# A change to a kernel

A Trainium2 kernel in raw Bass. Each change is traced through the code before it is run; then its result is given, and at the end why.

## The inputs

From the reference program:

~~~python
D_MODEL = 1024
BATCH = 1
SEQ = 256
DEPTH = 1
HEAD_DIM = 64
ROT_DIM = HEAD_DIM // 4
ROPE_THETA = 500000.0
NORM_EPS = 1e-6
NEG_INF = -1e30
BIG = 1e30
A_HEADS = 8
A_BLOCK = 256
A_TOPK = 3
A_QBLOCK = 64
B_HEADS = 8
B_KV_HEADS = 2
B_GROUP = B_HEADS // B_KV_HEADS
CMP_LEN = 32
CMP_STRIDE = 16
CMP_HIDDEN = 256
SLC_BLOCK = 64
SLC_TOPN = 16
WINDOW = 512
B_QBLOCK = 64
PEER_HEADS = 8
PEER_NKEYS = 128
PEER_N = PEER_NKEYS * PEER_NKEYS
PEER_QDIM = 256
PEER_HALF = PEER_QDIM // 2
PEER_TOPK = 16
PEER_CHUNK = 128
A_WIDTH = A_HEADS * HEAD_DIM
B_WIDTH = B_HEADS * HEAD_DIM
B_KV_WIDTH = B_KV_HEADS * HEAD_DIM
N_BRANCH = 2
IN_COLS = 3 * A_WIDTH + B_WIDTH + 6 * B_KV_WIDTH + 3 * B_HEADS + N_BRANCH * D_MODEL
DEPTH_2 = 2
CHUNK = 64
MEM_LEN = 256
SGU_BLOCK = 128
A_GROUPS = 4
A_WIDTH_2 = D_MODEL // 2
A_GROUP_DIM = A_WIDTH_2 // A_GROUPS
POOL_WINDOWS = (2, 4, 8, 16)
B_WIDTH_2 = D_MODEL // 2
B_GROUP_DIM = B_WIDTH_2 // len(POOL_WINDOWS)
C_WIDTH = D_MODEL
CONV_K = 3
def setup_inputs(seed=0):
    out = dict(first_inputs(seed))
    for name, value in second_inputs(seed + 1).items():
        if name != "x":
            out[name + "_2"] = value
    return out
def setup_inputs(seed=0):
    import zlib
    import numpy as np
    out = dict(_drawn_inputs(seed))
    spreads = {}
    factors = {'b_merge': 3.157,
     'a_q_g': 4.745,
     'a_k_g': 4.021,
     'b_q_g': 4.045,
     'b_kc_g': 6.275,
     'b_ks_g': 5.648,
     'b_kw_g': 5.597,
     'cmp_pos_k': 4.902,
     'cmp_k_b1': 8.0,
     'cmp_k_b2': 8.0,
     'cmp_v_b1': 5.91,
     'cmp_v_b2': 3.634,
     'sgu_ln_g_2': 7.22,
     'sgu_ln_b_2': 25.642,
     'sgu_b_2': 3.167,
     'ffn_conv_b_2': 8.0,
     'pool_scale_2': 3.466}
    for name, (base, spread) in spreads.items():
        noise = np.random.default_rng([zlib.crc32(name.encode()), seed]).standard_normal(out[name].shape)
        drawn = base * np.exp(spread * noise) if base else spread * noise
        out[name] = __import__('jax').numpy.asarray(drawn.astype(out[name].dtype))
    for name, factor in factors.items():
        out[name] = (out[name] * factor).astype(out[name].dtype)
    return out
~~~

## The kernel

This version passes the check below. Parts that the changes do not touch are left out, as marked.

~~~python
from contextlib import ExitStack
import numpy as np
import concourse.bass as bass
from concourse import mybir
F32 = mybir.dt.float32
F16 = mybir.dt.float16
U32 = mybir.dt.uint32
ALU = mybir.AluOpType
ACT = mybir.ActivationFunctionType
AXX = mybir.AxisListType.X
P = 128
D = 1024
KT = D // P
T = 256
TT = T // P
NEG = -1e30
NORM_EPS = 1e-6
LN_EPS = 1e-5
ALPHA = 4.0 ** 0.25
SLOT = 2048
RING = 4
HEAD = 64
ROT = 16
QSCALE = HEAD ** -0.5
PAIRS = 4
QK_COLS = 28 * HEAD
V_A = QK_COLS
V_B = V_A + 512
PROJ = V_B + 256
NCMP, CMP_LEN, CMP_STRIDE = 15, 32, 16
CJ = CMP_LEN // 2
EXPERT_BLOCKS = 128
HALF_BLOCKS = EXPERT_BLOCKS // 2
SPARSE_A = 64
SPARSE_B = 40
SETS_B = P // SPARSE_B
SPARSE = SPARSE_A + SPARSE_B
DENSE = T - SPARSE
GROUP = 8
GROUPS = DENSE // GROUP
# ... lines 41 to 49 stand in the diff
    return m if m < U_FIRST else m + PAIRS_HALF
def v_fetch(m):
    return m + U_FIRST if m < PAIRS_HALF else m + CHUNKS
TOPK = 16
PH = 8
GSCALE = 4096.0
FT = 22
FT_TAIL = 4
FT_PAIRS = FT // 2 - FT_TAIL
FT_TILED = 4
FT_SEVEN = FT - FT_TILED
def up_bank(j):
    return 4 + 2 * (j % 2) if j < FT_TILED + 2 else 2 * (j % 2)
def turn_banks(n, i):
    if n < 2:
        return ((0, 1), (2, 3))[i] if n == 0 else ((4, 5), (0, 1))[i]
    return (0, 1) if i == 0 else (4, 5)
def conv_bank(n):
    return ((1, 2, 3), (0, 6, 7))[n // 3 % 2][n % 3]
XH = 4
XSCALE = 256.0 ** -0.5
SECTIONS = [("k0", 4), ("proj", 10), ("bc", 1), ("mgate_a", 4), ("cmp", 4), ("mgate_b", 4),
            ("v0", 4), ("merge", 4), ("w_out", 4), ("peer_q", 8), ("k1", 4), ("v1", 4),
            ("peer_u", HALF_BLOCKS), ("peer_v", HALF_BLOCKS),
            ("ab_pool", 2), ("ab_v", 2), ("ab_out", 4),
            ("q0", 4), ("o0", 4), ("ffn0", 33),
            ("c_in", 12), ("c_out", 4),
            ("q1", 4), ("o1", 4), ("ffn1", 33)]
START, SLOTS = {}, 0
for _name, _n in SECTIONS:
    START[_name] = SLOTS
    SLOTS += _n
SMALL = {}
_at = 0
for _name, _n in [("ident", P), ("causal", 2 * P), ("cmp_mask", TT * HEAD), ("any_cmp", TT),
                  ("rope_c", TT * ROT), ("rope_s", TT * ROT), ("iota", P), ("norm_g", 2 * KT),
                  ("qk_g", 5 * HEAD), ("kc_g", HEAD), ("b_merge", 16), ("pos", 2 * CJ),
                  ("cmp_b1", 4), ("cmp_b2", 2 * HEAD), ("pool_scale", 4), ("sgu_b", 4),
                  ("ffn_conv", 2 * FT * 4), ("c_conv", KT * 3), ("fold", HEAD), ("fold_b", SPARSE_B)]:
    SMALL[_name] = (_at, _n)
    _at += _n
N_SMALL = _at
FIRST = {"w_bgate": (0, KT * 24), "keys": (192, 2 * P), "cmp_w2": (448, 4 * HEAD)}
N_FIRST = 704
SECOND = {}
_at = 0
for _name, _n in [("sgu_w", 4 * P), ("pool_w", 4 * P), ("sgu_ln", 1024), ("inv_count", 4 * T),
                  ("ln", 6 * 2 * D)]:
    SECOND[_name] = (_at, _n)
    _at += _n
N_SECOND = _at
N_SECOND_EARLY = SECOND["ln"][0]
STREAM_PART = 64
assert STREAM_PART % RING == 0
# ... lines 104 to 110 left out
    def link(self, ins):
        self.inc(ins)
        self.eng.wait_ge(self.sem, self.n + self.more)
def build(nc, streams, small_d, first_d, second_d, mem_d, x_d, u_rows, v_rows, held_d, kv_scratch, out_d):
    ctx = ExitStack()
    with ctx:
        def sb(name, shape, dt=F32):
# ... lines 118 to 125 left out
        iota_ah = sb("iota_ah", [P, TOPK, PH], F16)
        stat = sb("stat", [P, 96])
        exps = sb("minus_half", [P, 16])
        mark_cell = sb("mark_cell", [P, 1])
# ... lines 130 to 134 left out
        pairs = sb("sparse_pairs", [P, 2, CHUNKS])
        dots = sb("sparse_dots", [P, 2, CHUNKS])
        H_WORDS = EXPERT_BLOCKS * DENSE
        ARENA = H_WORDS + (ROWS + 4) * D + KT * T + KT * T
        arena = sb("arena", [P, ARENA])
# ... lines 140 to 151 left out
        first = a1.take(N_FIRST)
        w_bgate = first[:, 0:192].rearrange("p (k n) -> p k n", k=KT)
        keys = first[:, 192:448].rearrange("p (s n) -> p s n", s=2)
        cmp_w2 = first[:, 448:704].rearrange("p (k m n) -> p k m n", k=2, m=2)
# ... lines 156 to 195 left out
        cand = a2.take(8 * 256).rearrange("p (h n) -> p h n", h=PH)
        pick16 = cand.rearrange("p h n -> p (h n)").bitcast(F16)[:, 0:TOPK * TOPK * PH]\
# ... lines 198 to 200 left out
        top16 = a2.take(PH * TOPK).bitcast(F16).rearrange("p (s a h) -> p s a h", s=2, a=TOPK)
        val = a2.take(PH * TOPK).rearrange("p (h k) -> p h k", h=PH)
        pos_u = a2.take(PH * TOPK).rearrange("p (h k) -> p h k", h=PH)
        digit_u = a2.take(PH * TOPK).rearrange("p (h k) -> p h k", h=PH)
        digit16 = a2.take(PH * TOPK // 2).bitcast(F16).rearrange("p (k h) -> p k h", k=TOPK)
        gate = a2.take(PH * TOPK).rearrange("p (h k) -> p h k", h=PH)
        gate_r = a2.take(2 * PH).rearrange("p (s h) -> p s h", s=2)
        gate16 = a2.take(PH * TOPK // 2)
        routed = a2.take(TT * 4 * P).rearrange("p (i j n) -> p i j n", i=TT, j=4)
        pairs_out = a2.take(2 * PAIRS_HALF).rearrange("p (s m) -> p s m", s=2)
        pairs_out_b = a2.take(2 * SETS_B * PAIRS_B).rearrange("p (s m) -> p s m", s=2)
# ... lines 212 to 214 left out
        fetched = a3.take(ROWS * D).rearrange("p (b n) -> p b n", b=ROWS)
# ... lines 216 to 221 left out
        second = a4.take(N_SECOND)
        def s2(name):
            a, n = SECOND[name]
            return second[:, a:a + n]
# ... lines 226 to 302 left out
        x_sparse_psum, x_sparse_ready = sem("x_sparse_psum"), sem("x_sparse_ready")
        pairs_staged, pairs_in = sem("pairs_staged"), sem("pairs_in")
        row_in = [sem(f"row_in_{b}") for b in range(ROWS)]
# ... lines 306 to 337 left out
        def _(sp):
            half = SLOT // 2
            sp.dma_start(ring[:, 0, 0:half], streams[0][0][:, 0:half]).then_inc(first_half_in, 16)
            sp.dma_start(ring[:, 0, half:], streams[0][0][:, half:]).then_inc(loaded[0], 16)
            for r in range(1, RING):
                sp.dma_start(ring[:, r, :], streams[0][r]).then_inc(loaded[r], 16)
            for part, stream in enumerate(streams):
# ... lines 345 to 354 left out
            for i in range(TT):
                for hf in range(2):
                    sp.wait_ge(x_ready, 12 + 2 * i + hf + 1)
                    c = slice(512 * hf, 512 * (hf + 1))
# ... lines 359 to 361 left out
        def _(pe):
# ... lines 363 to 384 left out
            def turn_tile(n, i):
# ... lines 386 to 390 left out
                for hf, bank in enumerate(turn_banks(n, i)):
# ... lines 392 to 431 left out
            def tiles_in(n, weights, banks, between=None, after=None):
                held = []
                for i in range(TT):
# ... lines 435 to 439 left out
                    for s, bank in enumerate(banks):
# ... lines 441 to 533 left out
            def scores(u):
# ... lines 535 to 539 left out
                for r in range(2):
                    rows = slice(HEAD * r, HEAD * (r + 1))
                    bank = 2 * (u % 2) + r
                    if kind == "moba":
                        ins = pe.matmul(ps[:, bank, 0:n], qkT[rows, p, i * P:(i + 1) * P],
                                        qkT[rows, 4 + p, 0:n], start=True, stop=True)
                    else:
                        ins = pe.matmul(ps[:, bank, 0:2 * n].rearrange("q (b n) -> q b n", b=2),
                                        qkT[rows, 8 + p, i * P:(i + 1) * P],
                                        qkT[rows, 12:14, 0:n], start=True, stop=True)
# ... lines 550 to 567 left out
            def values(u):
# ... lines 569 to 572 left out
                c = slice(0, P)
# ... lines 574 to 593 left out
            def fill(n):
# ... lines 595 to 607 left out
                half, i, kh = (n - 8) // 4, n // 2 % 2, n % 2
# ... lines 609 to 612 left out
                if i == 0:
                    fill_slots[kh] = slot("v0", 2 * half + kh)
# ... lines 615 to 666 left out
            def sparse_rows():
                pe.wait_ge(pq_ready, 4)
                for k in range(KT):
                    for r in range(2):
                        pe.matmul(ps[HEAD * r:HEAD * (r + 1), k // 4, (k % 4) * P:(k % 4 + 1) * P],
                                  xT[:, k, T - SPARSE_A:T], ident, start=True, stop=True)
# ... lines 673 to 678 left out
            for h in range(4, PH):
# ... lines 680 to 683 left out
            pe.wait_ge(x_sparse_ready, 1)
# ... lines 685 to 691 left out
            key_scores(PH - 1)
# ... lines 693 to 696 left out
            for half in range(2):
                v1_slots = [slot("v1", 2 * half + kh) for kh in range(2)]
                for i in range(TT):
                    pe.wait_ge(xkv_ready, 8 + 4 + 2 * half + i - 1)
# ... lines 701 to 714 left out
            def up_block(w, o, n, first=False):
                if not first:
# ... lines 717 to 729 left out
            def gates(q, b, hf, first=False):
                pe.wait_ge(e_ready, q + 1)
                if not first:
# ... lines 733 to 738 left out
            def up_turn(m, blocks, n0, turns, first=False):
                for o in range(blocks):
                    if o % 2 == 0:
                        w = place_wait(base_u + (n0 + o) // 2, turns)
                    up_block(w, o, m * blocks + n0 + o, first and o < 2)
            up_turn(0, 8, 0, 0, first=True)
# ... lines 745 to 747 left out
            for n, i in enumerate(TILES):
                pe.wait_ge(routed_ready, n + 1)
                for j in range(4):
                    ins = pe.transpose(ps[:, 2 + n, j * P:(j + 1) * P], routed[:, i, j, :], ident)
# ... lines 752 to 754 left out
            def mixed(hf):
                g = 0
                for o in range(HALF_BLOCKS):
# ... lines 758 to 764 left out
                    while g < GROUPS and g * (HALF_BLOCKS - 2) <= o * GROUPS:
                        gates(hf * GROUPS + g, (hf * GROUPS + g) % 2, hf, first=(hf == 0 and g < 2))
# ... lines 767 to 823 left out
            for k in range(KT):
                for part, (name, n) in enumerate((("fold", SPARSE_A), ("fold_b", SPARSE_B))):
                    c = (k % 2) * T + (T - SPARSE_A, DENSE)[part]
# ... lines 827 to 985 left out
        def _(act):
            half = KT * T // 2
            act.dma_start(mem_raw[:, 0:half], mem_d[:, 0:half]).then_inc(mem_half_in, 16)
            act.dma_start(mem_raw[:, half:], mem_d[:, half:]).then_inc(mem_in, 16)
# ... lines 990 to 992 left out
            act.dma_start(first, first_d).then_inc(first_in, 16)
# ... lines 994 to 1066 left out
            def fill_copy(n):
# ... lines 1068 to 1072 left out
                half, i = (n - 8) // 4, n // 2 % 2
                if i == 0:
                    act.wait_ge(v_psum, half + 1)
                else:
                    act.wait_ge(slot_done, START["v0"] + 2 * half + 2)
                act.copy(v0_stage[:, i, half * 512:(half + 1) * 512], ps[:, 6, :]).then_inc(xkv_ready, 1)
# ... lines 1079 to 1099 left out
            for h in (2, 3):
                keys_copy(h - 2)
                query_copy(h)
            keys_copy(2)
            act.wait_ge(x_sparse_psum, 1)
            for q in range(4):
                ins = act.copy(x_sparse[:, q // 2, (q % 2) * 512:(q % 2 + 1) * 512], ps[:, q, :])
            ins.then_inc(x_sparse_ready, 1)
            for h in range(4, PH):
                query_copy(h)
                keys_copy(h - 1)
            for q in range(4):
                act.wait_ge(xres_T_psum, q + 1)
                act.copy(xres_T[:, 2 * q:2 * q + 2, :].rearrange("p k t -> p (k t)"), ps[:, q, :])\
                    .then_inc(xres_T_ready, 1)
            keys_copy(PH - 1)
            def gate_exponentials(n):
                act.wait_ge(gate_shift, n + 1)
                g = gate.rearrange("p h k -> p (h k)")
                act.activation(g, g, ACT.Exp).then_inc(gate_exp, 1)
            def spill_second(n, source):
                act.wait_ge(xkv_ready, 4 * (n + 1))
                if n == 3:
                    act.wait_ge(kv1_spilled, 16)
                act.dma_start(kv_scratch[1][:, (n - 2) * KT * T:(n - 1) * KT * T], source).then_inc(kv1_spilled, 16)
            for c in range(4):
                act.wait_ge(slot_done, START["k1"] + c + 1)
                act.copy(k1_stage[:, 2 * c:2 * c + 2, :].rearrange("p k t -> p (k t)"), ps[:, 4 + c % 2, :])\
                    .then_inc(xkv_ready, 1)
                if c == 2:
                    gate_exponentials(0)
            spill_second(2, yT.rearrange("p k t -> p (k t)"))
            for half in range(2):
                for i in range(TT):
                    if i == 0:
                        act.wait_ge(v_psum, 2 + half + 1)
                    else:
                        act.wait_ge(slot_done, START["v1"] + 2 * half + 2)
                    act.copy(v1_stage[:, i, half * 512:(half + 1) * 512], ps[:, 4 + i, :]).then_inc(xkv_ready, 1)
            spill_second(3, mT.rearrange("p k t -> p (k t)"))
            def expert_act(n, b, m):
                if b == 0:
                    act.wait_ge(expert_psum, m + 1)
                else:
                    act.wait_ge(slot_done, m + (START["peer_u"] + 1))
                act.activation(H[:, n, :], ps[:, b, 0:DENSE], ACT.Gelu_apprx_tanh).then_inc(expert_gelu, 1)
            at = 12
            with act.Fori(0, at) as n:
                for b in range(2):
                    expert_act(n * 2 + b, b, n)
            gate_exponentials(1)
            act.wait_ge(kv1_spilled, 32)
            with act.Fori(at, HALF_BLOCKS // 2) as n:
# ... lines 1153 to 1159 stand in the diff
            for c, dots_wanted, done in ((slice(0, PAIRS_HALF), PAIRS_HALF, dot_gelu),
                                         (slice(PAIRS_HALF, CHUNKS), CHUNKS, dot_gelu_b)):
                act.wait_ge(dot_ready, dots_wanted)
                act.activation(dots[:, 1, c], dots[:, 0, c], ACT.Gelu_apprx_tanh).then_inc(done, 1)
            act.wait_ge(slot_done, HELD_FREE)
            act.dma_start(held, held_d.rearrange("s p n -> p s n")).then_inc(held_in, 16)
            def turned(n, i):
                act.wait_ge(xt_psum, 4 * n + 2 * i + 1)
                act.copy(xT[:, 0:4, i * P:(i + 1) * P],
                         ps[:, turn_banks(n, i)[0], :].rearrange("p (k t) -> p k t", k=4)).then_inc(xT_by_act, 1)
            act.wait_ge(arena_free, 1)
            for q in range(2):
                act.wait_ge(slot_done, START["ab_pool"] + q + 1)
                act.copy(pool_a[:, 2 * q:2 * q + 2, 16:PADT],
                         ps[:, q, :].rearrange("p (g t) -> p g t", g=2)).then_inc(xb_copied, 1)
            def ab_half(c):
                if c == 0:
                    act.wait_ge(slot_done, START["ab_v"] + 2)
                else:
                    act.wait_ge(u_psum, 1)
                for i in range(TT):
                    ins = act.activation((v_sb, u_sb)[c][:, i, :], ps[:, (2, 4)[i] + c, :], ACT.Gelu_apprx_tanh)
                ins.then_inc(act_step, 1)
            ab_half(0)
            for q in range(4):
                act.wait_ge(xt_psum, 8 + q + 1)
                act.copy(xres[:, q // 2, (q % 2) * 512:(q % 2 + 1) * 512], ps[:, (6, 7, 0, 1)[q], :])\
                    .then_inc(xres_back, 1)
            ab_half(1)
            for q in range(2):
                act.wait_ge(pool_psum, q + 1)
                for g in range(2 * q, 2 * q + 2):
                    a = SMALL["pool_scale"][0] + g
                    act.activation(y2T[:, 4 + g, :], ps[:, q, (g % 2) * T:(g % 2 + 1) * T], ACT.Copy,
                                   scale=small[:, a:a + 1]).then_inc(y2_by_act, 1)
            def cross(layer):
                n = 3 + 3 * layer
                def query_copy(i, s):
                    if i == 0:
                        act.wait_ge(q_psum, 4 * layer + s + 1)
                    else:
                        act.wait_ge(slot_done, START[f"q{layer}"] + s + 1)
                    act.copy(xqT[:, 2 * s:2 * s + 2, i * P:(i + 1) * P],
                             ps[:, s, :].rearrange("p (k t) -> p k t", k=2)[:, :, i * P:(i + 1) * P])\
                        .then_inc(xq_ready, 1)
                def xexp(i, b):
                    act.wait_ge(xmax_ready, 4 * layer + 2 * i + b + 1)
                    for h in (2 * b, 2 * b + 1):
                        ins = act.activation(xprob[:, h, :], ps[:, 6 + b, (h % 2) * T:(h % 2 + 1) * T], ACT.Exp,
                                             bias=stat[:, 32 + h:33 + h], scale=XSCALE,
                                             accum_out=stat[:, 28 + h:29 + h])
                    ins.then_inc(xexp_ready, 1)
                def xturned(i):
# ... lines 1213 to 1288 left out
        def _(dve):
# ... lines 1290 to 1312 left out
            dve.tensor_copy(iota_ah[:], sm("iota")[:, 0:TOPK].unsqueeze(2).to_broadcast([P, TOPK, PH]))
# ... lines 1314 to 1384 left out
            def unit_max(u):
# ... lines 1386 to 1408 left out
                step.link(dve.memset(mark_cell[:], 0.0))
# ... lines 1410 to 1438 left out
            def compressed_keys():
# ... lines 1440 to 1442 left out
                for g in range(2):
                    rows, cols = slice(HEAD * g, HEAD * (g + 1)), slice(HEAD * g, HEAD * (g + 1))
                    dve.tensor_tensor(vc2[rows, cols], ps[rows, 5, HEAD:P], b2[rows, 1, :], ALU.add)
                link(dve.tensor_tensor(kcs[:, 1, :], kcs[:, 0, :], kcs[:, 0, :], ALU.mult))
                dve.tensor_reduce(stat[:, 40:41], kcs[:, 1, :], AXX, ALU.add).then_inc(kc_square, 1)
            def compressed_norm():
                dve.wait_ge(kc_rstd, 1)
                for g in range(2):
                    rows, cols = slice(HEAD * g, HEAD * (g + 1)), slice(HEAD * g, HEAD * (g + 1))
                    ins = dve.scalar_tensor_tensor(kc2[rows, cols], kcs[rows, 0, :], stat[rows, 41:42],
                                                   sm("kc_g")[rows, :], ALU.mult, ALU.mult)
# ... lines 1454 to 1468 left out
            for q in range(2):
                dve.wait_ge(slot_done, START["merge"] + 2 * q + 2)
                for j in range(4):
# ... lines 1472 to 1477 left out
                    dve.memset(mark_cell[:], 0.0).then_inc(merged_ready, 1)
            def add_out(i):
# ... lines 1480 to 1487 left out
                dve.memset(mark_cell[:], 0.0).then_inc(x_ready, 1)
            rms_rows(1)
            dve.wait_ge(xT_by_dve, 8)
            for k in range(KT):
                dve.memset(x_wide[:, k, SETS_B * SPARSE_B:], 0.0)
                dve.tensor_copy(x_wide[:, k, 0:SETS_B * SPARSE_B].rearrange("p (e t) -> p e t", e=SETS_B),
                                xT[:, k, DENSE:DENSE + SPARSE_B].unsqueeze(1)
                                .to_broadcast([P, SETS_B, SPARSE_B])).then_inc(x_wide_ready, 1)
            ti = top_i.bitcast(U32)
            pu = pos_u.bitcast(U32)
            du = digit_u.bitcast(U32)
            def best16(rows, src, vals, idx, between=0):
                for j in rows:
                    ins = dve.max(vals[:, j, 0:8], src[:, j, :])
                link(ins)
                row_dots(between)
                for j in rows:
                    ins = dve.max_index(idx[:, j, 0:8], vals[:, j, 0:8], src[:, j, :])
                link(ins)
                row_dots(between)
                for j in rows:
                    ins = dve.match_replace(src[:, j, :], vals[:, j, 0:8], src[:, j, :], -3e38)
                link(ins)
                row_dots(between)
                for j in rows:
                    ins = dve.max(vals[:, j, 8:16], src[:, j, :])
                link(ins)
                row_dots(between)
                for j in rows:
                    ins = dve.max_index(idx[:, j, 8:16], vals[:, j, 8:16], src[:, j, :])
                link(ins)
                row_dots(between)
            dots_done = [0]
            def row_dots(count):
                for m in range(dots_done[0], dots_done[0] + count):
                    f = u_fetch(m)
                    b = f % ROWS
                    dve.wait_ge(row_in[b], 16 * (f // ROWS + 1))
                    dve.tensor_tensor_reduce(fetched[:, b, :], fetched[:, b, :], x_sparse[:, m // PAIRS_HALF, :], 1.0, 0.0, ALU.mult, ALU.add,
                                             dots[:, 0, m:m + 1]).then_inc(dot_ready, 1)
                dots_done[0] += count
            dve.wait_ge(kv_spilled, 32)
            dve.wait_ge(iota_ready, 1)
            def candidates(heads):
                tv = top_v.rearrange("p (h s) k -> p h s k", s=2)
                c4 = cand.rearrange("p h (a b) -> p h a b", a=TOPK)
                for h in heads:
                    ins = dve.tensor_tensor(c4[:, h], tv[:, h, 0, :].unsqueeze(2).to_broadcast([P, TOPK, TOPK]),
                                            tv[:, h, 1, :].unsqueeze(1).to_broadcast([P, TOPK, TOPK]), ALU.add)
                link(ins)
            def pick(i, h0, nh, between=0):
                hs = slice(h0, h0 + nh)
                wide = [P, TOPK, TOPK, nh]
                for n in range(2):
                    ins = dve.tensor_copy(top16[:, n, :, hs], ti.rearrange("p (h s) k -> p s k h", s=2)[:, n, :, hs])
                link(ins)
                pk, d16 = pick16[:, :, :, hs], digit16[:, :, hs]
                for n in range(2):
                    if n == 0:
                        link(dve.tensor_single_scalar(du[:, hs], pu[:, hs], 4, ALU.logical_shift_right))
                    else:
                        link(dve.tensor_single_scalar(du[:, hs], pu[:, hs], 15, ALU.bitwise_and))
                    link(dve.tensor_copy(d16, du[:, hs].rearrange("p h k -> p k h")))
                    row_dots(between)
                    link(dve.tensor_tensor(pk, d16.unsqueeze(2).to_broadcast(wide),
                                           iota_ah[:, :, hs].unsqueeze(1).to_broadcast(wide), ALU.is_equal))
                    link(dve.tensor_tensor(pk, pk, top16[:, n, :, hs].unsqueeze(1).to_broadcast(wide), ALU.mult))
                    for w in (8, 4, 2):
                        link(dve.tensor_tensor(pk[:, :, 0:w], pk[:, :, 0:w], pk[:, :, w:2 * w], ALU.add))
                    link(dve.tensor_tensor(routed[:, i, n, :].rearrange("p (h k) -> p k h", h=PH)[:, :, hs],
                                           pk[:, :, 0], pk[:, :, 1], ALU.add))
# ... lines 1559 to 1564 stand in the diff
                dve.wait_ge(keys_copied, h + 1)
                best16(range(2 * h, 2 * h + 2), sc[:, 1], top_v, ti)
                candidates([h])
# ... lines 1568 to 1576 stand in the diff
                    candidates(range(PH))
                    best16(range(PH), cand, val, pu, 2)
                    shift_gates()
                    pick(i, 0, PH, 3)
                    row_dots(DOTS_ROUTING - dots_done[0])
                dve.wait_ge(gate_exp, turn_no + 1)
                link(dve.tensor_reduce(gate_r[:, 0, :], gate, AXX, ALU.add))
                link(dve.reciprocal(gate_r[:, 1, :], gate_r[:, 0, :]))
                link(dve.tensor_tensor(gate, gate, gate_r[:, 1, :].unsqueeze(2).to_broadcast([P, PH, TOPK]),
                                       ALU.mult))
# ... lines 1587 to 1600 stand in the diff
                link(dve.tensor_copy(g16, gf))
                link(dve.tensor_copy(routed[:, i, 2, :], g16))
                dve.tensor_tensor(routed[:, i, 3, :], gf, routed[:, i, 2, :], ALU.subtract)\
                    .then_inc(routed_ready, 1)
            adds_done = [0]
            def row_adds(count):
                for m in range(adds_done[0], adds_done[0] + count):
                    f, part = v_fetch(m), m // PAIRS_HALF
                    b = f % ROWS
                    dve.wait_ge(row_in[b], 16 * (f // ROWS + 1))
                    total = sparse_sum[:, part, :]
                    if m % PAIRS_HALF == 0:
                        dve.tensor_scalar(total, fetched[:, b, :], dots[:, 0, m:m + 1], None, ALU.mult)\
                            .then_inc(row_added, 1)
                    else:
                        dve.wait_ge(row_added, m)
                        dve.scalar_tensor_tensor(total, fetched[:, b, :], dots[:, 0, m:m + 1], total,
                                                 ALU.mult, ALU.add).then_inc(row_added, 1)
                adds_done[0] += count
            row_dots(DOTS_FIRST - dots_done[0])
            for n, i in enumerate(TILES):
                dve.wait_ge(routed_psum, n + 1)
                w = min(P, DENSE - i * P)
                dve.tensor_copy(sel16[:, :, i * P:i * P + w],
                                ps[:, 2 + n, :].rearrange("p (j t) -> p j t", j=4)[:, :, 0:w]).then_inc(sel_ready, 1)
            dve.wait_ge(sel_ready, 2)
            dve.wait_ge(iota_ready, 1)
            def one_hots(g, q, b, hf, first=False):
                if not first:
                    dve.wait_ge(gates_psum, q - 1)
                def key(j, n):
                    return sel16[:, j, g * GROUP:(g + 1) * GROUP].unsqueeze(2).to_broadcast([P, GROUP, n])
                def numbers(a, n):
                    return iota16[:, a:a + n].unsqueeze(1).to_broadcast([P, GROUP, n])
                dve.tensor_tensor(e2[:, b], numbers(0, P), key(1, P), ALU.is_equal)
                link(dve.tensor_tensor(e_same[:, b], numbers(hf * HEAD, HEAD), key(0, HEAD), ALU.is_equal))
                gates_of = sel16[:, 2:4, g * GROUP:(g + 1) * GROUP].unsqueeze(3).to_broadcast([P, 2, GROUP, HEAD])
                dve.tensor_tensor(e1[:, b], e_same[:, b].unsqueeze(1).to_broadcast([P, 2, GROUP, HEAD]), gates_of,
                                  ALU.mult).then_inc(e_ready, 1)
            def apply_gates(g, q, b, hf):
                dve.wait_ge(gates_psum, q + 1)
                h = H[:, hf * HALF_BLOCKS:(hf + 1) * HALF_BLOCKS, g * GROUP:(g + 1) * GROUP]
                dve.scalar_tensor_tensor(h, h, 1.0 / GSCALE, ps[:, 2 + b, :].rearrange("p (t n) -> p n t", t=GROUP),
                                         ALU.mult, ALU.mult).then_inc(gates_applied, 1)
            def weigh(c, gelu, ready):
                dve.wait_ge(gelu, 1)
                dve.tensor_tensor(dots[:, 0, c], dots[:, 1, c], pairs[:, 1, c], ALU.mult).then_inc(ready, 1)
                dve.wait_ge(ready, 1)
# ... lines 1649 to 1655 stand in the diff
                    one_hots(g, q, q % 2, hf, first=(hf == 0 and g < 2))
                    if g:
                        apply_gates(g - 1, q - 1, (q - 1) % 2, hf)
                    if hf == 0:
                        row_dots(DOTS_FIRST + (U_FIRST - DOTS_FIRST) * (g + 1) // GROUPS - dots_done[0])
                    else:
                        row_adds(48 * (g + 1) // GROUPS - adds_done[0])
                apply_gates(GROUPS - 1, (hf + 1) * GROUPS - 1, ((hf + 1) * GROUPS - 1) % 2, hf)
            row_adds(PAIRS_HALF - adds_done[0])
            row_dots(CHUNKS - dots_done[0])
            weigh(slice(PAIRS_HALF, CHUNKS), dot_gelu_b, weight_b_ready)
            row_adds(CHUNKS - LAST_ADDS - adds_done[0])
            def residual(i, q):
                c = slice(i * P, (i + 1) * P)
                dve.tensor_tensor(xT[:, 2 * q:2 * q + 2, c],
                                  ps[:, 4 + q, :].rearrange("p (k t) -> p k t", k=2)[:, :, c],
                                  xres_T[:, 2 * q:2 * q + 2, c], ALU.add).then_inc(x2_ready, 1)
            dve.wait_ge(slot_done, START["ab_pool"])
            for q in range(4):
                residual(0, q)
            row_adds(CHUNKS - adds_done[0])
            for q in range(4):
                dve.wait_ge(peer_psum, q + 1)
                residual(1, q)
            dve.wait_ge(x2_ready, 8)
            dve.memset(mark_cell[:], 0.0).then_inc(arena_free, 1)
            def turned(n, i):
                dve.wait_ge(xt_psum, 4 * n + 2 * i + 2)
                dve.tensor_copy(xT[:, 4:8, i * P:(i + 1) * P],
                                ps[:, turn_banks(n, i)[1], :].rearrange("p (k t) -> p k t", k=4))\
                    .then_inc(xT_by_dve, 1)
            dve.wait_ge(second_early_in, 16)
            dve.memset(sgu_w[HEAD:P, :, 0:HEAD], 0.0)
            for a in (pool_a, pool_b, pool_c):
                ins = dve.memset(a[:, :, 0:16], 0.0)
            ins.then_inc(pads_zero, 1)
            dve.wait_ge(pads_zero, 1)
            dve.wait_ge(xb_copied, 2)
            link(dve.tensor_tensor(pool_b[:, :, 16:PADT], pool_a[:, :, 16:PADT], pool_a[:, :, 15:PADT - 1], ALU.add))
            link(dve.tensor_tensor(pool_c[:, 1:4, 16:PADT], pool_b[:, 1:4, 16:PADT], pool_b[:, 1:4, 14:PADT - 2], ALU.add))
            link(dve.tensor_tensor(pool_b[:, 2:4, 16:PADT], pool_c[:, 2:4, 16:PADT], pool_c[:, 2:4, 12:PADT - 4], ALU.add))
            link(dve.tensor_tensor(pool_c[:, 3:4, 16:PADT], pool_b[:, 3:4, 16:PADT], pool_b[:, 3:4, 8:PADT - 8], ALU.add))
            for g, s_ in enumerate((pool_b, pool_c, pool_b, pool_c)):
                ins = dve.tensor_tensor(s_[:, g, 16:PADT], s_[:, g, 16:PADT], inv_count[:, g, :], ALU.mult)
            link(ins)
            for g, s_ in enumerate((pool_b, pool_c, pool_b, pool_c)):
                v = pool_a[:, g, 16:PADT]
                ins = dve.tensor_tensor(v, s_[:, g, 16:PADT], v, ALU.subtract)
            ins.then_inc(pooled_ready, 1)
            dve.wait_ge(act_step, 1)
            for i in range(TT):
                st = stat[:, 64 + 12 * i:70 + 12 * i]
                link(dve.bn_stats(st, v_sb[:, i, :]))
                dve.bn_aggr(stat[:, 50 + 2 * i:52 + 2 * i], st).then_inc(moments_ready, 1)
# ... lines 1710 to 1729 left out
            def layer_norm(n, done):
                if n == 0:
                    dve.wait_ge(xres_back, 4)
                for i in range(TT):
# ... lines 1734 to 1762 left out
                    for c in ((slice(0, 512), slice(512, D)) if n == 5 else (slice(0, D),)):
# ... lines 1764 to 1920 left out
                dve.memset(ag[:, b, AG - T - 2:AG - T], 0.0)
                ins = dve.memset(gpad[:, b, 0:2], 0.0)
            ins.then_inc(pads_zero, 1)
            feed_forward(0)
            link(dve.memset(cpad[:, :, 0:2], 0.0))
            for j in range(KT):
                m, o = j // 2, j % 2
                b_bank, b_t = conv_bank(3 * m + o), o
                c_bank, c_t = conv_bank(3 * m + 2 * o), 1 - o
                wa = SMALL["c_conv"][0] + 3 * j
                dve.wait_ge(c_h_copied, j + 1)
                link(dve.tensor_tensor(cpad[:, o, 2:T + 2], ps[:, c_bank, c_t * T:(c_t + 1) * T], chs[:, o, :],
                                       ALU.mult))
                link(dve.tensor_scalar(ccv[:, o, :], cpad[:, o, 0:T], small[:, wa:wa + 1], None, ALU.mult))
                for k in (1, 2):
                    link(dve.scalar_tensor_tensor(ccv[:, o, :], cpad[:, o, k:T + k], small[:, wa + k:wa + k + 1],
                                                  ccv[:, o, :], ALU.mult, ALU.add))
                dve.tensor_tensor(y2T[:, j, :], ps[:, b_bank, b_t * T:(b_t + 1) * T], ccv[:, o, :], ALU.mult)\
                    .then_inc(c_ready, 1)
            layer_norm(3, START["c_out"] + 4)
            cross(1)
            for b in range(2):
                dve.memset(ag[:, b, AG - T - 2:AG - T], 0.0)
                ins = dve.memset(gpad[:, b, 0:2], 0.0)
            ins.then_inc(pads_zero, 1)
            feed_forward(1)
        @block.gpsimd
        def _(pool):
            step = Count(pool, pool_step)
            link = step.link
            link(pool.memset(exps[:], -0.5))
            def inv_root(dst, src, n, scale, eps):
                link(pool.tensor_scalar(dst, src, scale, eps, ALU.mult, ALU.add))
                return pool.tensor_tensor(dst, dst, exps[:, 0:n], ALU.pow)
            def row_inverse(n):
                for i in range(TT):
                    c = 2 * n + i
                    pool.wait_ge(squares_ready, c + 1)
                    inv_root(stat[:, 4 + c:5 + c], stat[:, c:c + 1], 1, 1.0 / D, NORM_EPS).then_inc(rstd_ready, 1)
            row_inverse(0)
            HALF_KV = KT * T
            def spill(n, source):
                pool.wait_ge(xkv_ready, 4 * (n + 1))
                if n:
                    pool.wait_ge(kv_spilled, 16 * n)
                part = slice(HALF_KV * (n % 2), HALF_KV * (n % 2 + 1))
                pool.dma_start(kv_scratch[n // 2][:, part], source).then_inc(kv_spilled, 16)
            spill(0, mT.rearrange("p k t -> p (k t)"))
            for grp in range(4):
                n = 16 if grp < 3 else 8
                pool.wait_ge(qk_squares, grp + 1)
                inv_root(stat[:, 24:24 + n], stat[:, 8:8 + n], n, 1.0 / HEAD, NORM_EPS).then_inc(qk_rstd, 1)
            pool.wait_ge(kc_square, 1)
# ... lines 1974 to 1981 stand in the diff
                pool.indirect_dma_start(
                    fetched[:, b, :], None, table,
                    bass.IndirectOffsetOnAxis(ap=pairs[:, 0, m:m + 1].bitcast(U32), axis=0),
                    bounds_check=EXPERT_BLOCKS * P - 1, oob_is_err=True).then_inc(row_in[b], 16)
            b_first = T - SPARSE - P
            def fetch_u(m):
                fetch(u_rows, m, u_fetch(m) % ROWS)
            def fetch_v(m):
                fetch(v_rows, m, v_fetch(m) % ROWS)
            for m in range(U_FIRST):
# ... lines 1992 to 2000 stand in the diff
                            .then_inc(pairs_in, 16)
            for m in range(PAIRS_HALF):
                if m < ROWS:
                    pool.wait_ge(dot_ready, U_FIRST - ROWS + 1 + m)
                else:
                    pool.wait_ge(row_added, m - ROWS + 1)
                fetch_v(m)
            for m in range(U_FIRST, CHUNKS):
                if m < U_FIRST + ROWS:
                    pool.wait_ge(row_added, PAIRS_HALF - ROWS + 1 + m - U_FIRST)
                else:
                    pool.wait_ge(dot_ready, m - ROWS + 1)
                fetch_u(m)
            for m in range(PAIRS_HALF, CHUNKS):
                if m < PAIRS_HALF + ROWS:
                    pool.wait_ge(dot_ready, CHUNKS - ROWS + 1 + m - PAIRS_HALF)
                else:
                    pool.wait_ge(row_added, m - ROWS + 1)
                fetch_v(m)
            pool.wait_ge(arena_free, 1)
            pool.wait_ge(kv1_spilled, 32)
            def load_ln(n):
                a = N_SECOND_EARLY + 2 * D * n
                if n:
                    pool.wait_ge(second_ln_in, 16 * n)
                pool.dma_start(second[:, a:a + 2 * D], second_d[:, a:a + 2 * D]).then_inc(second_ln_in, 16)
            def load_kv(layer):
                if layer:
                    pool.wait_ge(kv_in, 16)
                pool.dma_start(kv_all[:, 4096 * layer:4096 * (layer + 1)], kv_scratch[layer]).then_inc(kv_in, 16)
            pool.dma_start(second[:, 0:N_SECOND_EARLY], second_d[:, 0:N_SECOND_EARLY]).then_inc(second_early_in, 16)
            load_ln(0)
            load_kv(0)
            def ln_inverse(k):
                for i in range(TT):
                    pool.wait_ge(moments_ready, 2 * k + i + 1)
                    inv_root(stat[:, 54 + i:55 + i], stat[:, 51 + 2 * i:52 + 2 * i], 1, 1.0, LN_EPS)\
                        .then_inc(ln_rstd, 1)
            for k in range(7):
                ln_inverse(k)
                if 1 <= k <= 5:
                    load_ln(k)
                if k == 2:
                    load_kv(1)
            pool.wait_ge(out_stored, 64)
def _slots_feature(w):
    m = w.shape[1] // 256
    return w.reshape(KT, P, m, 256).transpose(2, 1, 0, 3).reshape(m, P, SLOT)
def _slots_token(w):
    m = w.shape[1] // 512
    return w.reshape(2, 4, P, m, 512).transpose(3, 0, 2, 1, 4).reshape(2 * m, P, SLOT)
def _slots_rows(w):
    m = w.shape[0] // 256
# ... lines 2054 to 2096 left out
def _small(a):
# ... lines 2098 to 2101 left out
    row = np.arange(P)[:, None]
# ... lines 2103 to 2125 left out
    put("fold_b", np.concatenate([np.eye(SPARSE_B)] * SETS_B + [np.zeros((P - SETS_B * SPARSE_B, SPARSE_B))]))
# ... lines 2127 to 2148 left out
def kernel(**inputs):
# ... lines 2150 to 2155 left out
    arrays = {f"stream_{n}": v for n, v in enumerate(parts)} | {"small_params": _small(a), "first_params": _first(a),
# ... lines 2157 to 2169 left out
~~~

## The check

Each version is built for the chip and then run in the instruction-level simulator with its race detector on. The run must end, and the outputs must be finite and agree with the reference within bounds. A version can fail by a data race, a semaphore race, a deadlock, NaN or inf, wrong values, a read of memory that it has not written, or a refusal by the build. The simulator fills memory that was never written with NaN and refuses most reads of bytes that still belong to an earlier tile. The race detector takes semaphore waits and drains, with what follows from them, as order. Queue order serves between TensorE's matmuls and transposes, except in the row-tile case below; on another engine it does not order a compute instruction's write after an earlier compute instruction's read, whatever the distance. It also counts as data races, when nothing orders them, two engines on one PSUM bank and 32-partition quadrant, reads included; two matmuls from different row tiles of one tiling mode into one bank and quadrant; and two Pool instructions in which different Q7 cores both read or both write the same 16 partitions, the cores being counted from each operand's start partition. A wait on an engine's compute instruction covers its earlier compute instructions. Most reads of SBUF or PSUM bytes last written under another tensor's name are refused, padding included.

## Change 1, to the kernel above

~~~diff
--- before.py
+++ after.py
@@ -41,9 +41,12 @@
 PAIRS_HALF = 64
 PAIRS_B = -(-P // SETS_B)
 CHUNKS = PAIRS_HALF + PAIRS_B
+PH_LATE = 4
+DOTS_HEAD = 2
+DOTS_EARLY = DOTS_HEAD * PH_LATE
 DOTS_ROUTING = 30
 DOTS_FIRST = 50
-LAST_ADDS = 21
+LAST_ADDS = 28
 ROWS = 7
 U_FIRST = 96
 def u_fetch(m):
@@ -1153,7 +1156,7 @@
                 for b in range(2):
                     expert_act(n * 2 + b, b, n)
             act.wait_ge(sel_ready, 2)
-            act.wait_ge(pairs_in, 16 * (1 + SETS_B))
+            act.wait_ge(pairs_in, 16 * (3 + SETS_B))
             with act.Fori(HALF_BLOCKS // 2, EXPERT_BLOCKS // 2) as n:
                 for b in range(2):
                     expert_act(n * 2 + b, b, n)
@@ -1559,6 +1562,17 @@
             def shift_gates():
                 dve.tensor_tensor(gate, val, val[:, :, 0:1].to_broadcast([P, PH, TOPK]), ALU.subtract)\
                     .then_inc(gate_shift, 1)
+            def stage_rows(half):
+                link(dve.memset(mark_cell[:], 0.0))
+                rows, c = slice(P - SPARSE_A, P), slice(half * PAIRS_HALF // 2, (half + 1) * PAIRS_HALF // 2)
+                first, second = (routed[rows, 1, n, half * PAIRS_HALF:(half + 1) * PAIRS_HALF]
+                                 .rearrange("p (m r) -> p r m", r=2) for n in range(2))
+                for r, dst in enumerate((pairs, pairs_out)):
+                    ins = dve.scalar_tensor_tensor(dst[rows, 0, c].bitcast(U32), first[:, r], float(P), second[:, r],
+                                                   ALU.mult, ALU.add)
+                ins.then_inc(pairs_staged, 1)
+                if half == 0:
+                    dve.wait_ge(x_sparse_ready, 1)
             dve.memset(pairs_out_b[0:P // 2, :, P:], 0.0)
             dve.memset(pairs[3 * P // 4:P, :, PAIRS_HALF:], 0.0)
             for h in range(PH):
@@ -1568,9 +1582,11 @@
                 best16([h], cand, val, pu)
                 if h == PH - 1:
                     shift_gates()
+                if h >= PH - PH_LATE:
+                    row_dots(DOTS_HEAD)
                 if h % 4 == 3:
                     pick(1, h - 3, 4)
-            dve.wait_ge(x_sparse_ready, 1)
+                    stage_rows(h // 4)
             for turn_no, i in enumerate(TILES):
                 if turn_no:
                     best16(range(16), sc[:, i], top_v, ti, 2)
@@ -1587,14 +1603,12 @@
                 gf = gate.rearrange("p h k -> p (h k)")
                 if i == 1:
                     up_rows, b_rows = slice(P - SPARSE_A, P), slice(0, P // 2)
-                    for dst, rows, h0, n in ((pairs, up_rows, 0, PAIRS_HALF),
-                                             (pairs_out, up_rows, PAIRS_HALF, PAIRS_HALF),
-                                             (pairs_out_b, b_rows, 0, P)):
-                        dve.scalar_tensor_tensor(dst[rows, 0, 0:n].bitcast(U32), routed[rows, 1, 0, h0:h0 + n],
-                                                 float(P), routed[rows, 1, 1, h0:h0 + n],
-                                                 ALU.mult, ALU.add)
-                        dve.tensor_copy(dst[rows, 1, 0:n], gf[rows, h0:h0 + n])\
-                            .then_inc(pairs_staged, 1)
+                    gates_of = gf[up_rows].rearrange("p (m r) -> p r m", r=2)
+                    for r, dst in enumerate((pairs, pairs_out)):
+                        dve.tensor_copy(dst[up_rows, 1, 0:PAIRS_HALF], gates_of[:, r])
+                    dve.scalar_tensor_tensor(pairs_out_b[b_rows, 0, 0:P].bitcast(U32), routed[b_rows, 1, 0, :],
+                                             float(P), routed[b_rows, 1, 1, :], ALU.mult, ALU.add)
+                    dve.tensor_copy(pairs_out_b[b_rows, 1, 0:P], gf[b_rows]).then_inc(pairs_staged, 1)
                     dve.wait_ge(pairs_staged, 3)
                 g16 = gate16.bitcast(F16)
                 link(dve.tensor_scalar(gf, gf, GSCALE, None, ALU.mult))
@@ -1649,7 +1663,7 @@
             for hf in range(2):
                 dve.wait_ge(expert_gelu, HALF_BLOCKS * (hf + 1))
                 if hf:
-                    dve.wait_ge(pairs_in, 16 * (1 + SETS_B))
+                    dve.wait_ge(pairs_in, 16 * (3 + SETS_B))
                     weigh(slice(0, PAIRS_HALF), dot_gelu, weight_ready)
                 for g in range(GROUPS):
                     q = hf * GROUPS + g
@@ -1974,8 +1988,11 @@
             inv_root(stat[:, 41:42], stat[:, 40:41], 1, 1.0 / HEAD, NORM_EPS).then_inc(kc_rstd, 1)
             spill(1, kv_stage[:, HALF_KV:])
             row_inverse(1)
-            pool.wait_ge(pairs_staged, 3)
-            pool.dma_start(pairs[0:SPARSE_A, :, 0:PAIRS_HALF], pairs_out[SPARSE_A:P]).then_inc(pairs_in, 16)
+            def rows_of(half):
+                c = slice(half * PAIRS_HALF // 2, (half + 1) * PAIRS_HALF // 2)
+                pool.wait_ge(pairs_staged, half + 1)
+                pool.dma_start(pairs[0:SPARSE_A, 0, c], pairs_out[SPARSE_A:P, 0, c]).then_inc(pairs_in, 16)
+            rows_of(0)
             pool.wait_ge(pairs_in, 16)
             pool.wait_ge(kv_spilled, 32)
             def fetch(table, m, b):
@@ -1992,9 +2009,14 @@
                 if m >= ROWS:
                     pool.wait_ge(dot_ready, m - ROWS + 1)
                 if m == PAIRS_HALF:
-                    pool.wait_ge(pairs_in, 16 * (1 + SETS_B))
+                    pool.wait_ge(pairs_in, 16 * (3 + SETS_B))
                 fetch_u(m)
-                if m == 3:
+                if m == ROWS + DOTS_EARLY - 1:
+                    rows_of(1)
+                    pool.wait_ge(pairs_in, 32)
+                if m == ROWS + DOTS_EARLY + 1:
+                    pool.wait_ge(pairs_staged, 3)
+                    pool.dma_start(pairs[0:SPARSE_A, 1, 0:PAIRS_HALF], pairs_out[SPARSE_A:P, 1]).then_inc(pairs_in, 16)
                     for e in range(SETS_B):
                         pool.dma_start(pairs[SPARSE_B * e:SPARSE_B * (e + 1), :, PAIRS_HALF:],
                                        pairs_out_b[b_first:b_first + SPARSE_B, :, PAIRS_B * e:PAIRS_B * (e + 1)])\
~~~

### Trace

1. The hunks, in order.
- Constants: PH_LATE = 4, DOTS_HEAD = 2, DOTS_EARLY = 8; LAST_ADDS goes from 21 to 28.
- ACT: the `pairs_in` wait goes from 16*(1+SETS_B) to 16*(3+SETS_B).
- DVE: new `stage_rows(half)` writes row numbers into `pairs` and `pairs_out`, increments `pairs_staged`, and for half 0 waits on `x_sparse_ready`.
- DVE head loop: `row_dots(2)` for h = 4..7; `stage_rows` after each `pick(1, h - 3, 4)`; the old `x_sparse_ready` wait is gone.
- DVE, i == 1: gates copied with stride 2; `pairs_out_b` staged; one increment.
- DVE `weigh`: the new `pairs_in` total.
- Pool: `rows_of(0)` before the fetches; `rows_of(1)` after fetch 14; gate and B-set DMAs after fetch 16; the total at m == 64.

2. Values first: SETS_B = 128//40 = 3, PAIRS_B = 43, CHUNKS = 107, ROWS = 7, U_FIRST = 96. Does the even/odd split pair rows and gates alike? In `stage_rows`, column c = 32*half + m' takes entry 64*half + 2m' + r, so column m is entry 2m + r. The gate view `"p (m r) -> p r m"` gives column m entry 2m + r as well. Both halves of the entries are still covered once, by r = 0 in `pairs` and r = 1 in `pairs_out`.

3. Counts of `pairs_staged`: `stage_rows(0)` gives 1, `stage_rows(1)` gives 2, the last tensor_copy gives 3. All are on DVE, and a wait covers the earlier instructions. Pool waits for 1, 2, 3. `dve.wait_ge(pairs_staged, 3)` also covers the reads of `gf` before `tensor_scalar(gf, gf, ...)` rewrites it. The counts agree.

4. Counts of `pairs_in`: `rows_of(0)` 16, `rows_of(1)` 32, gates 48, three sets 96. 16*(3+3) = 96 in ACT, DVE and Pool. The waits for 16 and 32 each stand directly after their own DMA and before the next one, so no later DMA can fill the count.

5. Are row numbers present for each fetch? Fetches 0..14 read `pairs[:, 0, m]` with m < 32, staged by half 0. `rows_of(1)` and its wait for 32 precede fetch 15, so columns 32..63 exist early. Column 64 waits for 96. `stage_rows(1)` writes columns 32..63 while the fetches in flight read columns below 15: disjoint. `rows_of(0)` reads `pairs_out` plane 0, columns 0..31, while later DVE writes touch 32..63 or plane 1. Nothing overlaps.

6. Is `pairs_out` memory free after h = 3? It is taken somewhere after `top16` in the a2 list. `routed` and `pairs_out_b` there are already written by that time. The line for `pairs_out` is not ambiguous: `pairs_out = a2.take(2 * PAIRS_HALF)` lies between the two. Whether `fetched` overlaps something still live during heads 4..7 depends on left-out arena lines, so nothing is claimed.

7. Deadlock? ACT issues `x_sparse_ready` before `keys_copy(3)`, and DVE at h = 3 has waited for `keys_copied` 4, so the moved wait is met. Heads 4..7 run dots 0..7, which need fetches 0..7; fetch 7 needs `dot_ready` 1, and fetch 14 needs 8, reached at h = 7. `rows_of(1)` then needs `pairs_staged` 2, which DVE reaches without Pool. Fetch 15 needs `dot_ready` 9, which comes in turn 1; DVE does not need Pool's later DMAs before that. No cycle appears.

8. Does the number of dots still fit the routing budget? `best16` calls `row_dots(between)` five times and `pick` calls it twice. Turn 1 runs `best16(range(16), ..., 2)` = 10, `best16(range(PH), cand, val, pu, 2)` = 10, `pick(i, 0, PH, 3)` = 6. Before the change that was 26, and `row_dots(DOTS_ROUTING - dots_done[0])` added 4. Now 8 head dots precede: 8 + 10 + 10 + 6 = 34, above DOTS_ROUTING = 30.

9. What does `row_dots(30 - 34)` do? `range(34, 34 + -4)` is empty, but `dots_done[0] += count` sets the counter back from 34 to 30. The next call, `row_dots(DOTS_FIRST - dots_done[0])` = `row_dots(20)`, runs m = 30..49. Dots 30, 31, 32 and 33 are issued a second time.

10. Follow the second dot 30. `u_fetch(30)` = 30, b = 30 % 7 = 2, wait `row_in[2]` ≥ 16*(4+1) = 80. The first pass already met that. Meanwhile Pool's fetch 37 (also slot 2) waits `dot_ready` ≥ 31, which the first dot 30 supplied, so it is issued with `row_in[2]` rising toward 96. DVE never waits for 96 before this repeat. The repeated `tensor_tensor_reduce` reads and writes `fetched[:, 2, :]` in place, with no order against the indirect DMA's write. The Trainium skill's DMA page gives the full completion increment as the only proof of landing, and that wait is absent.

11. The surplus continues: the four repeats raise `dot_ready` to 38 while only dots 0..33 are truly done. Fetch 41 waits for 35, met by the repeated dot 30, and overwrites slot 6 before dot 34 reads it. Fetches 37 and 44 can also be in flight together on `row_in[2]`, a later semaphore hazard. The second ACT gelu can also start on 107 increments with four dots missing. Values would be wrong too.

12. LAST_ADDS = 28: 107 - 28 = 79 adds before the residual, above the 64 done, so that count stays positive. In the hf == 0 loop the target runs above 50, so it is positive as well.

13. Weighing: synchronisation counts, layout and progress hold. The negative dot count is fixed at build time and certain on every schedule. The first consequence is the repeated dot 30 on slot 2 against fetch 37; the `row_in` confusion and wrong values come later. The forecast is a data race on `fetched`.

Verdict before the run: it fails with a data race (chance of passing: 4 in 100).

### Result

The version failed with a data race.

~~~text
RaceCondition: Single-core race (core 0)
READ(arena) without proper synchronization with prior op WRITE(arena) that updates row_in_2 to 96, but this READ only waited on row_in_2 >= 80. The prior op is SDMA packets on SWDGE queue 0 (qPoolDynamic) engines 0,1,2,3,4,5,6,7,8,9,10,11,12,13,14,15 (#45 on engine 0).
Prior Instruction I-11245 :  PL DMACopy out=[dt.float32@arena_set+21504:[[34816, 128], [1, 1024]]] in=[dt.float32@u_rows_set:[[1024, 16384], [1, 1024]], dt.uint32@sparse_pairs_set+37:[[214, 128], [1, 1]], R[Pool_val_16383_11243]] queue=qPoolDynamic mode=Copy oob_is_err=True cce_op=AluOpType.bypass single_packet=False ant_dge_precooked=False  update:S[row_in_2]+=16
Current Instruction I-8665 : DVE TENSOR_TENSOR_REDUCE wait:S[row_in_2]>=80 out=[dt.float32@arena_set+21504:[[34816, 128], [1, 1024]], dt.float32@sparse_dots_set+30:[[214, 128], [1, 1]]] in=[dt.float32@arena_set+21504:[[34816, 128], [1, 1024]], dt.float32@arena_set+26624:[[34816, 128], [1, 1024]], 0, 1] isa_opcode=174 verify=True op_name=TENSOR_TENSOR_REDUCE rd1_en=True subdim=0 shape=CustomDveShape.TTSS imm2=0.0 row=2 perf_max=0 stateful=False 
~~~

## Trying a fix

Steps 8 to 10 found it: DOTS_ROUTING stayed at 30. The current instruction is the repeated dot 30 (sparse_dots+30, row_in_2 >= 80); the prior one is fetch 37 (sparse_pairs+37, row_in_2 to 96). The budget must include the eight DOTS_EARLY dots, so no count goes negative.

~~~diff
--- before.py
+++ after.py
@@ -45,5 +45,5 @@
 DOTS_HEAD = 2
 DOTS_EARLY = DOTS_HEAD * PH_LATE
-DOTS_ROUTING = 30
+DOTS_ROUTING = DOTS_EARLY + 30
 DOTS_FIRST = 50
 LAST_ADDS = 28
~~~

The budget becomes 38: 34 dots precede the closing call, which adds four, and 12 remain before DOTS_FIRST = 50. Each dot runs once, so fetch 37 follows the only dot 30. The printed later differences stay positive, ending at 107 dots and 107 adds. The waits for 32 and 96 on `pairs_in` hold. The remaining risk is a fault hidden behind this one, such as LAST_ADDS = 28 against left-out lines. Chance of passing: 88 in 100.

The patched version passed the check.

The pass confirms that the doubled dots are gone: 38 - 34 leaves four. It does not single out 38, and the patched version was not run on a chip. By the same sum a budget of 34, the 26 dots and the eight early ones, would already keep the count from going negative. The patch cures the fault, keeps the whole change and adds no wait.

## Why change 1 failed

Each dot works in place on a slot of `fetched`, and the increment of `dot_ready` that follows it gives that slot back to Pool. A dot may therefore be issued once for each fetch; the Trainium skill's page on DMA bandwidth and descriptors takes only the full completion increment as proof that data has landed. Before the change 26 dots stood before the closing call, below the budget of 30, so the counter never went back.

A chip would be harmed too. Nothing holds the repeated dot and the later fetch apart, and the repeat finds either the product that the first, in-place dot left or bytes of the later fetch, never the whole row that it needs.

The trace in hindsight. Steps 8 to 10 decided it, and they hold: the sum of the calls, the counter set back, and the repeat against the next fetch of its slot.

One remark in step 7 is false as worded: DVE does not reach `pairs_staged` 2 "without Pool", since `stage_rows(1)` follows dots 0 to 7, which need Pool's fetches 0 to 7. Those fetches stand before `rows_of(1)` in Pool's order, so the conclusion that there is no cycle stands.

Step 6 left open what the arena lines decide. The patched version keeps the staging, the `pairs_in` totals and the fetch order, so its pass settles, for the check only, the questions of steps 2 to 7 and 12. The surplus effects in step 11 recount correctly, but the failing run stopped before them, and the patched version lacks them.

To carry over. When work calls are added before a call of the form "target minus done", sum the calls at that point and see whether the count goes negative: an empty `range` with an unconditional `+= count` rewinds the counter and repeats work whose buffers have been released.
